# A change to a kernel

A Trainium2 kernel in raw Bass. Each change is traced through the code before it is run; then its result is given, and at the end why.

## The inputs

From the reference program:

~~~python
D_MODEL = 1024
BATCH = 1
SEQ = 2048
DEPTH = 2
DEC_BATCH = 8
DEC_SEQ = 16
PAST_LEN = 128
CHUNK = 64
N_PAST_CHUNKS = 8
PAST_BAND = N_PAST_CHUNKS * CHUNK
BAND = (N_PAST_CHUNKS + 1) * CHUNK
MIX_WIDTH = 3 * D_MODEL // 4
X_WIDTH = D_MODEL // 4
D_INNER = MIX_WIDTH + X_WIDTH
HD_A = 64
H_A = MIX_WIDTH // HD_A
REL_CLIP = 128
DK_B = 128
DV_B = 128
H_B = MIX_WIDTH // DK_B
H_X = 4
HD_X = X_WIDTH // H_X
N_MEM = 256
N_MIXERS = 2
N_A = (DEPTH + 1) // 2
N_B = DEPTH // 2
D_PROJ = 3 * MIX_WIDTH + X_WIDTH + D_INNER
EPS = 1e-6
NEG = -1e30
F32 = jnp.float32
kernel_name = 'hybrid_streaming_encoder_step'
_drawn_inputs = setup_inputs
def setup_inputs(seed: int = 0) -> dict:
    key = jax.random.key(seed)
    ks = jax.random.split(key, 18)
    band_len = min(PAST_BAND, PAST_LEN)
    def nrm(k, shape, s=1.0):
        return s * jax.random.normal(k, shape, F32)
    return {
        'x_prompt': nrm(ks[0], (BATCH, SEQ, D_MODEL)),
        'x_sample': nrm(ks[1], (DEC_BATCH, DEC_SEQ, D_MODEL)),
        'cache_a_k': nrm(ks[2], (N_A, DEC_BATCH, band_len, H_A, HD_A)),
        'cache_a_v': nrm(ks[3], (N_A, DEC_BATCH, band_len, H_A, HD_A)),
        'state_b': nrm(ks[4], (N_B, DEC_BATCH, H_B, DK_B, DV_B), 0.3),
        'cache_mem_k': nrm(ks[5], (DEPTH, DEC_BATCH, N_MEM, H_X, HD_X)),
        'cache_mem_v': nrm(ks[6], (DEPTH, DEC_BATCH, N_MEM, H_X, HD_X)),
        'mem_prompt': nrm(ks[7], (BATCH, N_MEM, D_MODEL)),
        'ln_g': 1.0 + nrm(ks[8], (DEPTH, D_MODEL), 0.02),
        'w_in': nrm(ks[9], (DEPTH, D_MODEL, D_PROJ), D_MODEL ** -0.5),
        'w_out': nrm(ks[10], (DEPTH, D_INNER, D_MODEL), D_INNER ** -0.5),
        'rel_bias_table': nrm(ks[11], (N_A, H_A, 2 * REL_CLIP + 1), 0.5),
        'lower_bounds': nrm(ks[12], (N_B, MIX_WIDTH)),
        'hgrn_norm_g': 1.0 + nrm(ks[13], (N_B, MIX_WIDTH), 0.02),
        'mem_norm_g': 1.0 + nrm(ks[14], (DEPTH, D_MODEL), 0.02),
        'w_mem_kv': nrm(ks[15], (DEPTH, D_MODEL, 2 * X_WIDTH), D_MODEL ** -0.5),
        'final_g': 1.0 + nrm(ks[16], (D_MODEL,), 0.02),
    }
def setup_inputs(seed=0):
    import zlib
    import numpy as np
    out = dict(_drawn_inputs(seed))
    spreads = {}
    factors = {'hgrn_norm_g': 6.024, 'mem_norm_g': 2.773, 'final_g': 2.858}
    for name, (base, spread) in spreads.items():
        noise = np.random.default_rng([zlib.crc32(name.encode()), seed]).standard_normal(out[name].shape)
        drawn = base * np.exp(spread * noise) if base else spread * noise
        out[name] = __import__('jax').numpy.asarray(drawn.astype(out[name].dtype))
    for name, factor in factors.items():
        out[name] = (out[name] * factor).astype(out[name].dtype)
    return out
~~~

## The kernel

This version passes the check below. Parts that the changes do not touch are left out, as marked.

~~~python
from contextlib import ExitStack
import concourse.bass as bass
from concourse import mybir
F32 = mybir.dt.float32
F32R = mybir.dt.float32r
U32 = mybir.dt.uint32
ALU = mybir.AluOpType
ACT = mybir.ActivationFunctionType
AX_X = mybir.AxisListType.X
P = 128
D = 1024
KD = D // P
# ... lines 13 to 19 left out
HA, HD = 12, 64
HX = 4
NMEM = 256
# ... lines 23 to 25 left out
BAND = 640
# ... lines 27 to 95 left out
        self.sem, self.loads = sem(name), []
# ... lines 97 to 112 left out
class Early:
    COUNT, TILES = 5, [TS, 0, 1, 2, 3]
# ... lines 115 to 121 left out
        self.ss, self.ms, self.rs = small
        self.neg_half = neg_half
        self.s_in = [sem(f"np_in{i}") for i in range(self.COUNT)]
        self.s_sq, self.s_ms, self.s_rs, self.s_xn = (sem(f"np_{n}") for n in ("sq", "ms", "rs", "xn"))
# ... lines 126 to 144 left out
class Opening:
    RING = 5
# ... lines 147 to 161 left out
        self.s_ldq, self.s_ldv, self.s_ldg = (sem(f"pb_{n}0") for n in ("ldq", "ldv", "ldg"))
        self.s_raw, self.s_val = ([sem(f"pb_{n}{i}") for i in range(3)] for n in ("raw", "val"))
        self.bias = far("pb_bias", [P, HA, BAND])
# ... lines 165 to 174 left out
        for part, at in ((half, 511), (new, 639)):
# ... lines 176 to 184 left out
        for at, to, src, done in ((0, self.raw[0], part(mk, 0, 0), self.s_raw[0]), (1, self.raw[1], part(mk, 0, 1), self.s_raw[0]),
                                  (2, self.vspare[:, 0], part(mv, 0, 0), self.s_val[0]),
                                  (3, self.vspare[:, 1], part(mv, 0, 1), self.s_val[0]),
                                  (4, self.late[0], part(mk, 1, 0), self.s_raw[1]), (5, self.late[1], part(mk, 1, 1), self.s_raw[1]),
                                  (6, self.vspare[:, 2], part(mv, 1, 0), self.s_val[1]),
                                  (7, self.q[:], cols(GQ, MG), self.s_ldq), (8, self.xq[:], cols(GX, 2), self.s_ldq),
# ... lines 191 to 196 left out
class Sample:
# ... lines 198 to 222 left out
    def step(self, nc, dve, i):
        m, two = 1 << (i - 1), self.two
        if i == 1:
            dve.wait_ge(self.s_q1, 1)
        else:
            dve.wait_ge(self.s_st, i - 1)
            dve.wait_ge(self.s_ca, i - 1)
        n = MIX // (2 * m)
        tot = two(self.tm[m], 1)
        nc.vector.tensor_tensor(two(self.qm[2 * m], m)[:, :, 1], two(self.qm[m], m)[:, :, 1],
                                tot[:, :, 0].to_broadcast([P, n, m]), ALU.mult)
        nc.vector.tensor_tensor(two(self.km[2 * m], m)[:, :, 0], two(self.km[m], m)[:, :, 0],
                                tot[:, :, 1].to_broadcast([P, n, m]), ALU.mult)
        nc.vector.tensor_tensor(self.tm[2 * m].unsqueeze(2), tot[:, :, 0], tot[:, :, 1], ALU.mult).then_inc(self.s_st, 1)
# ... lines 237 to 245 left out
class Halves:
# ... lines 247 to 268 left out
    def width(p):
# ... lines 270 to 291 left out
    def low(self, nc, dve, p, j):
# ... lines 293 to 295 left out
class Terms:
# ... lines 297 to 299 left out
    ON_DVE, ON_POOL = (0, 1, 3), (5, 6)
# ... lines 301 to 343 left out
    def add(self, nc, eng, step):
# ... lines 345 to 350 left out
        on, done = (nc.vector, self.s_dve) if j in self.ON_DVE else (nc.gpsimd, self.s_pool)
# ... lines 352 to 378 left out
    def low(self, nc, dve, step):
# ... lines 380 to 385 left out
class Room:
    WIDE = 2 * (HALF + SHALF)
# ... lines 388 to 394 left out
        self.ss, self.ms, self.rs = (sb(f"pj{l}_{n}", [P, 4 * (PASSES - 1)]) for n in ("ss", "ms", "rs"))
class Chain:
    def __init__(self, eng, sem):
        self.eng, self.sem, self.n = eng, sem, 0
# ... lines 399 to 510 left out
def begin(nc, sem, sb_in, ps_in, v, x, w, x_of, keep):
# ... lines 512 to 514 left out
    RING, PIECES, PER = 5, 8, 2
    order = ["m0", "m1", TS, 0, 1, 2, 3]
    S_ALL = len(order)
# ... lines 518 to 522 left out
    s_sq, s_ms, s_rs, s_xn, s_tp, s_xT = (sem(f"bg_{n}") for n in ("sq", "ms", "rs", "xn", "tp", "xT"))
# ... lines 524 to 533 left out
        at = max(0, 2 * (s - 1))
# ... lines 535 to 538 left out
    with ExitStack() as ctx:
# ... lines 540 to 545 left out
        ss, ms, rs = (sb(f"bg_{n}", [P, S_ALL]) for n in ("ss", "ms", "rs"))
# ... lines 547 to 778 left out
def project(nc, l, sem, ps_in, v, x, w, x_of, proj, keep, room, early, samp, opening):
    ident, g_ln, neg_half = v["ident"], v["g_ln"], v["neg_half"]
    ALL, TILES = PASSES * STEPS, 4 * (PASSES - 1)
# ... lines 782 to 787 left out
    s_sq, s_ms, s_rs, s_xn, s_tp = (sem(f"pj{l}_{n}") for n in ("sq", "ms", "rs", "xn", "tp"))
# ... lines 789 to 796 left out
        at = (i - 1) % 2 * P + (SHALF if i < 3 else 0)
# ... lines 798 to 818 left out
    with ExitStack() as ctx:
# ... lines 820 to 828 left out
        WIDE, nat, out, sig, junk, ss, ms, rs = (
# ... lines 830 to 856 left out
        with nc.Block() as block:
# ... lines 858 to 1063 left out
            def _(dve):
# ... lines 1065 to 1132 left out
                for t in range(ALL + 2 * TERMS):
# ... lines 1134 to 1153 left out
                    if p < PASSES - 1:
# ... lines 1155 to 1158 left out
                        if c in (1, 3, 5, 7) and j == 6:
                            dve.wait_ge(s_rs, i + 1)
                            nc.vector.tensor_scalar(nat[i % 2][:], nat[i % 2][:], rs[:, i:i + 1], None, ALU.mult).then_inc(s_xn, 1)
# ... lines 1162 to 1247 left out
class Next:
    MASKED, BLK = 6, P // 4
    ROWS, LATE_ROWS = (0, 1, 2, 3, 6, 7, 4, 5), (6, 7)
    def __init__(self, sem, sb):
# ... lines 1252 to 1258 left out
        self.s_ldt, self.s_ldv, self.s_ldq, self.s_ldg = (sem(f"hg_{n}") for n in ("ldt", "ldv", "ldq", "ldg"))
# ... lines 1260 to 1269 left out
    def load_gate(self, sp, proj, t):
        sp.dma_start(self.gate[:, 0:3], self.cols(proj, GG, 3, t)).then_inc(self.s_ldg, 16)
        sp.dma_start(self.gate[:, 4:7], self.cols(proj, GG + 3, 3, t)).then_inc(self.s_ldg, 16)
        sp.dma_start(self.gate[:, 3:KD:4], self.cols(proj, GG + MG, 2, t)).then_inc(self.s_ldg, 16)
def sample_mix(nc, sem, sb_in, sb_far_in, ps_in, v, o_s, woh, wol, wor, samp, ahead):
# ... lines 1275 to 1284 left out
    s_sc, s_mn, s_exp, s_xt, s_xp, s_pv = (sem(f"sm_{n}") for n in ("sc", "mn", "exp", "xt", "xp", "pv"))
    s_qz, s_kz, s_o, s_kv, s_dec, s_new = (sem(f"sm_{n}") for n in ("qz", "kz", "o", "kv", "dec", "new"))
    s_sq, s_ms, s_rs, s_rx, s_wh, s_wl, s_wlp = (sem(f"sm_{n}") for n in ("sq", "ms", "rs", "rx", "wh", "wl", "wlp"))
    with ExitStack() as ctx:
# ... lines 1289 to 1300 left out
        ssq, ms, rs = (sb(f"sm_{n}", [P, MG]) for n in ("ssq", "ms", "rs"))
        ind, par = (sb(f"sm_{n}", [P, 2]) for n in ("ind", "par"))
        offs = sb("sm_offs", [P, 512])
        pt = [sb(f"sm_pt{u}", [P, 512]) for u in range(HX)]
        mn, tot, rx = (sb(f"sm_{n}", [P, HX]) for n in ("mn", "tot", "rx"))
        qz = [sb(f"sm_qz{i}", [P, SB * P]) for i in range(2)]
        seen = sb("sm_se", [P, HX, 512])
        se = [seen[:, u] for u in range(HX)]
# ... lines 1309 to 1325 left out
        with nc.Block() as block:
# ... lines 1327 to 1348 left out
            def _(pool):
# ... lines 1350 to 1380 left out
                nc.gpsimd.tensor_tensor(rs[:], ms[:], neg_half[:, 0:MG], ALU.pow).then_inc(s_rs, 1)
# ... lines 1382 to 1384 left out
            def _(pe):
# ... lines 1386 to 1429 left out
                def turn(u):
                    pe.wait_ge(s_exp, u + 1)
                    if u >= 2:
                        pe.wait_ge(s_xp, u - 1)
                    for i in range(4):
                        ins = nc.tensor.transpose(TP[u % 2][:, i * P:(i + 1) * P], se[u][:, i * P:(i + 1) * P], ident[:])
                    ins.then_inc(s_xt, 1)
                def values(u):
# ... lines 1438 to 1441 left out
                    for qd in range(QUADS):
                        rows = slice(QR * qd, QR * (qd + 1))
                        for i in range(4):
                            ins = nc.tensor.matmul(OB[rows, col:col + HD], pt[u][:, i * P + QR * qd:i * P + QR * (qd + 1)],
# ... lines 1446 to 1459 left out
                def sums(h):
                    hs = slice(h * P, (h + 1) * P)
                    pe.wait_ge(s_kz, h + 1)
                    if h == 0:
                        pe.wait_ge(s_exp, HX)
# ... lines 1465 to 1513 left out
            def _(dve):
# ... lines 1515 to 1524 left out
                def least(u):
                    dve.wait_ge(s_sc, u + 1)
                    nc.vector.tensor_tensor_reduce(se[u][:], score_bank(u), offs[:], 1.0, 3e38, ALU.add, ALU.min,
# ... lines 1528 to 1570 left out
                for h in range(MG):
                    if h + 2 < MG:
                        spread_queries(h + 2)
                    if h == MG - 1:
                        dve.wait_ge(s_sq, MG)
                        nc.vector.tensor_scalar(ms[:], ssq[:], 1.0 / P, EPS, ALU.mult, ALU.add).then_inc(s_ms, 1)
                        dve.wait_ge(s_exp, HX)
                        nc.vector.reciprocal(rx[:], tot[:]).then_inc(s_rx, 1)
# ... lines 1579 to 1588 left out
                dve.wait_ge(s_rs, 1)
                for at, n in ((0, 4), (4, 2)):
                    cs = slice(at * P, (at + n) * P)
                    nc.vector.tensor_tensor(three(o_s[:, cs]), three(OB[:, cs]),
                                            rs[:, at:at + n].unsqueeze(2).to_broadcast([P, n, P]), ALU.mult)
            @block.scalar
            def _(act):
# ... lines 1596 to 1602 left out
                def exp(u):
                    act.wait_ge(s_mn, u + 1)
                    nc.scalar.activation(se[u][:], se[u][:], ACT.Exp, bias=mn[:, u:u + 1], scale=-1.0,
                                         accum_out=tot[:, u:u + 1]).then_inc(s_exp, 1)
                def probs(u):
                    act.wait_ge(s_xt, u + 1)
                    nc.scalar.copy(pt[u][:], TP[u % 2][:]).then_inc(s_xp, 1)
# ... lines 1610 to 1649 left out
def prompt_band(nc, l, sem, sb_in, sb_far_in, ps_in, v, early, opening):
    ident, proj, mem_kT, mem_v, seqmask = (v[n] for n in ("ident", "proj", "mem_kT", "mem_v", "seqmask"))
    PAIRS, RING, LOW = KD, Opening.RING, 3
    TILES = NT + 1
    U_ALL = TILES * PAIRS
    XP, QUADS, QR = HX // 2, 4, 32
    SWIDE = Opening.SWIDE
# ... lines 1657 to 1664 stand in the diff
    s_ldq, s_ldv, s_ldg = ([first, sem(f"pb_{n}1")] for n, first in (("ldq", opening.s_ldq), ("ldv", opening.s_ldv), ("ldg", opening.s_ldg)))
    s_raw = opening.s_raw + [sem(f"pb_raw{i}") for i in range(3, PAIRS)]
    s_val = opening.s_val + [sem(f"pb_val{i}") for i in range(3, PAIRS)]
    s_w = [sem(f"pb_w{k}") for k in range(KD)]
    s_pb1, s_pb2, s_vo = (sem(f"pb_{n}") for n in ("pb1", "pb2", "vo"))
# ... lines 1670 to 1672 left out
    with ExitStack() as ctx:
# ... lines 1674 to 1685 left out
        bias = opening.bias
# ... lines 1687 to 1692 left out
        gt = [opening.gate, sb("pb_gate1", [P, KD, P])]
        xt = [sb(f"pb_x{i}", [P, D]) for i in range(2)]
        se = [[sb(f"pb_se{i}{h}", [P, BAND]) for h in range(2)] for i in range(2)]
        pt = [[sb(f"pb_pt{i}{h}", [P, BAND + (P if h else 8)]) for h in range(2)] for i in range(2)]
        mn = sb("pb_mn", [P, 4])
        warm = sb("pb_warm", [P, 1])
        tot = sb("pb_tot", [P, 4])
        rs = sb("pb_rs", [P, 4])
        par = sb("pb_par", [P, 2])
        rb = [sb(f"pb_rb{i}", [P, P]) for i in range(2)]
        yh = [sb("pb_yh0", [P, KD, P], F32R), yh1]
        with ExitStack() as over:
            y = [sb_in(over)("pb_y0", [P, KD, P]), y1]
        yl = [sb("pb_yl0", [P, KD, P], F32R), yl1]
# ... lines 1707 to 1733 left out
        def tiles_of(T, p):
            if T == 0:
                return 4 if p < XP else 3
            return min(T, RING) if p < MG else NMEM // P
        def low_of(n):
            return min(LOW, (n + 1) // 2)
        def step(u):
            return divmod(u, PAIRS)
# ... lines 1742 to 1747 left out
        def gate_loads(job):
            return 16 * (job // 2 + 1) + (16 if job % 2 == 0 else 0)
        def sum_of(job, half):
            return SC[0][:, 0:512] if (job, half) == (NT, 1) else OP[:]
        def turned_to(u, h):
            return TP if u < PAIRS or u % 2 and h else SC[h]
# ... lines 1754 to 1756 left out
        def deferred(u):
            return u % 2 == 0 and u > PAIRS and not is_cross(*step(u))
        def scores_at(u, h, first, count):
            if u < PAIRS:
# ... lines 1761 to 1765 left out
        staged = gt[1][:, 0:MG].rearrange("p g n -> p (g n)")
        with nc.Block() as block:
            @block.sync
            def _(sp):
# ... lines 1770 to 1778 left out
                def load_values(T):
                    wait(sp, s_tv, T)
                    sp.dma_start(tT[:], cols(GV, MG, T)).then_inc(s_ldv[T % 2], 16)
                def load_gate(job):
                    wait(sp, s_y, 2 * job - 2)
                    sp.dma_start(gt[job % 2][:], cols(GG, KD, job)).then_inc(s_ldg[job % 2], 16)
# ... lines 1785 to 1805 left out
                def band_bias(part, s_in):
                    sp.dma_start(bias[:, :, part], bass.AP(v["ext"].tensor, P - 1 + part.start,
                                                           [[767, P], [P * 768, HA], [1, part.stop - part.start]])).then_inc(s_in, 16)
                def store_values(T):
                    sp.wait_ge(s_va, T + 1)
                    sp.wait_ge(s_vd, T + 1)
# ... lines 1812 to 1846 left out
                sp.wait_ge(s_sc, 2 * (PAIRS - 1))
# ... lines 1848 to 1856 left out
                for T in range(2, TILES):
                    sp.wait_ge(s_sc, 2 * PAIRS * (T - 1))
                    load_queries(T)
                    load_values(T)
                    if T > RING:
                        sp.wait_ge(s_sc, 2 * (PAIRS * (T - 1) + MG))
                    load_keys(T)
                    if T == 2:
                        sp.wait_ge(s_min, 2 * PAIRS)
# ... lines 1866 to 1870 left out
                sp.wait_ge(s_min, 2 * (PAIRS * NT + MG))
# ... lines 1872 to 1877 left out
                for i in range(4):
                    sp.wait_ge(s_tka, i + 2)
                    sp.wait_ge(s_tkd, i + 2)
                    sp.dma_start(v["a_k_prompt"][0, 0, i * P:(i + 1) * P].rearrange("p h d -> p (h d)"),
                                 (pt[i][1][:] if i < 2 else q[i - 2][:].rearrange("p g n -> p (g n)"))).then_inc(s_ko, 16)
                sp.wait_ge(s_xadd, 2 * NT + 2)
# ... lines 1884 to 1886 left out
            def _(pool):
                def store(job):
                    pool.wait_ge(s_xadd, 2 * job + 2)
                    pool.dma_start(v["x_mid"][tile_of(job)], xt[job % 2][:]).then_inc(s_stx[job % 2], 16)
                def spread(u):
                    at = 2 * (u % 2)
                    pool.wait_ge(s_rs, u + 1)
# ... lines 1894 to 1919 stand in the diff
            @block.tensor
            def _(pe):
                def keys_turn(p, r):
                    n = rounds_before(p) + r
                    if r == 0:
# ... lines 1925 to 1932 left out
                def scores_sample(u, p):
                    done = rounds_before(p + 1)
                    pe.wait_ge(s_kea, (done + 1) // 2)
                    pe.wait_ge(s_ked, done // 2)
# ... lines 1937 to 1956 left out
                def scores(u):
# ... lines 1958 to 1965 left out
                    if u == PAIRS:
                        pe.wait_ge(s_min, 2 * u)
                    elif u > PAIRS + 1:
                        pe.wait_ge(s_eva, 2 * u - 1 - u % 2)
                        pe.wait_ge(s_evd, 2 * u - 1 - u % 2)
                        if p == 0:
                            pe.wait_ge(s_va, T + 1)
                            pe.wait_ge(s_vd, T + 1)
# ... lines 1974 to 1979 left out
                    n = tiles_of(T, p)
                    at, edge = 0, 1 if u % 2 else 4
                    while at < n:
                        slot = (T + 1 - n + at) % RING
                        size = min(2, n - at, RING - slot, edge - at if at < edge else 2)
                        if u % 2 == 0 and u > PAIRS and at == edge:
                            pe.wait_ge(s_eva, 2 * u)
                            pe.wait_ge(s_evd, 2 * u)
                        for h in range(2):
# ... lines 1989 to 1991 left out
                            done = (at == 0 and deferred(u - 1)) + (at + size == n and not deferred(u))
                            if done:
                                ins.then_inc(s_sc, done)
                        at += size
                def turn(u, h):
                    T, p = step(u)
                    n = tiles_of(T, p)
# ... lines 1999 to 2005 stand in the diff
                    elif u % 2 == 0:
                        pe.wait_ge(s_exp if is_cross(T, p) else s_min, 2 * u + 3)
                    elif h == 0 and u % 2:
                        pe.wait_ge(s_eva, 2 * u - 1)
                        pe.wait_ge(s_evd, 2 * u - 1)
                    if u == 0 and h == 0:
                        pe.wait_ge(s_tka, 1)
                        pe.wait_ge(s_tkd, 1)
                    if T == 0 and p == MG + 1 and h == 0:
                        pe.wait_ge(s_va, 2)
                        pe.wait_ge(s_vd, 2)
# ... lines 2017 to 2023 stand in the diff
                    ins.then_inc(s_tp, 1)
                def values_sample(p):
                    pt_of = pt[p % 2]
                    slot = p % 4 * P
                    pe.wait_ge(s_val[p], 16 * (len(VALS[p]) + (1 if p == 1 else 0)))
# ... lines 2029 to 2051 left out
                def values(u):
                    T, p = step(u)
                    n = tiles_of(T, p)
                    pe.wait_ge(s_eva, 2 * u + 2)
                    pe.wait_ge(s_evd, 2 * u + 2)
                    if p % 4 == 0:
                        wait(pe, s_y, 2 * T + p // 4)
# ... lines 2059 to 2062 left out
                    for i in range(n):
                        for h in range(2):
# ... lines 2065 to 2070 left out
                            ins = nc.tensor.matmul(OB[rows, slot], val, pt[u % 2][h][:, i * P:(i + 1) * P],
# ... lines 2072 to 2078 left out
                def turn_values(T):
                    pe.wait_ge(s_ldv[T % 2], 16 * (T // 2 + 1))
                    wait(pe, s_eva, 2 * (PAIRS * (T - 1) + MG + 1))
                    wait(pe, s_evd, 2 * (PAIRS * (T - 1) + MG + 1))
                    turn_six(TP if T < 2 else SC[1], lambda g: tT[:, g]).then_inc(s_tv, 1)
                def turn_keys(n, T):
                    slot = T % RING
                    if n == 0:
                        pe.wait_ge(s_ldk[0], 16)
                        pe.wait_ge(s_va, 1)
                        pe.wait_ge(s_vd, 1)
                    else:
                        pe.wait_ge(s_eva, 2 * U_ALL)
                        pe.wait_ge(s_evd, 2 * U_ALL)
# ... lines 2093 to 2095 left out
                def project(job, first, last):
                    for n in range(first, last):
                        c, part = divmod(n, 3)
                        half, k = divmod(c, KD)
                        if part == 0 and k == 0 and (job, half) != (NT, 1):
                            wait(pe, s_xadd, 2 * job + half)
                        if part == 0 and k % 4 == 0:
                            pe.wait_ge(s_yh, 2 * job + k // 4 + 1)
                        if part == 2 and k % 4 == 0:
                            pe.wait_ge(s_yl, 2 * job + k // 4 + 1)
# ... lines 2106 to 2108 left out
                        ins = nc.tensor.matmul(sum_of(job, half), (yl if part == 2 else yh)[job % 2][:, k],
                                               (wol if part == 1 else woh)[:, group_of(job, k), cs],
                                               start=(k == 0 and part == 0), stop=(k == KD - 1 and part == 2))
                        if k == KD - 1 and part == 2:
                            ins.then_inc(s_op, 1)
# ... lines 2114 to 2123 left out
                for p in range(PAIRS):
                    turn(p, 0)
                    if 0 < p < PAIRS - 2:
                        keys_turn(p + 2, 0)
                    scores(p + 1)
                    turn(p, 1)
                    if p + 2 < PAIRS:
                        keys_turn(p + 2, 1)
                    if p == MG:
                        turn_values(1)
                    values(p)
# ... lines 2135 to 2141 stand in the diff
                    turn(u, 1)
                    project(T - 1, 6 * p + 3 + lead, 6 * p + 6 + lead)
                    turn(u + 1, 0)
                    project(T - 1, 6 * p + 6 + lead, 6 * p + 9)
                    if p == MG and T < NT:
                        turn_values(T + 1)
                    turn(u + 1, 1)
                    project(T - 1, 6 * p + 9, 6 * p + 12)
                    if u + 2 < U_ALL:
# ... lines 2151 to 2159 left out
            def _(dve):
                def low_min(u, h):
                    T, p = step(u)
                    at = 2 * (u % 2) + h
                    dve.wait_ge(s_sc, 2 * u + h + 1)
                    n = tiles_of(T, p)
                    if is_cross(T, p):
                        nc.vector.tensor_reduce(mn[:, at:at + 1], scores_at(u, h, u % 2, n), AX_X, ALU.min).then_inc(s_min, 1)
                        return
                    if sampled_cross(T, p):
                        add = offs
                    elif T == 0:
                        if p == XP and h == 0:
                            dve.wait_ge(s_sb, 32 * SB)
                        add = bias[:, 2 * (p - XP) + h, 0:SWIDE]
                    else:
                        if p == 0 and h == 0 and T <= 2:
                            dve.wait_ge(s_bias, T)
                        add = bias[:, 2 * p + h, (RING - n) * P:]
                    nc.vector.tensor_tensor_reduce(se[u % 2][h][:, 0:n * P], scores_at(u, h, 0, n), add, 1.0, 3e38, ALU.add, ALU.min,
                                                   mn[:, at:at + 1]).then_inc(s_min, 1)
                def inverse(u):
                    at = 2 * (u % 2)
                    dve.wait_ge(s_exp, 2 * u + 2)
                    nc.vector.reciprocal(rs[:, at:at + 2], tot[:, at:at + 2]).then_inc(s_rs, 1)
                def high(u, h):
                    T, p = step(u)
# ... lines 2187 to 2195 stand in the diff
                        ins = nc.vector.memset(pt[u % 2][h][:, BAND:BAND + 1], 0.0)
                    ins.then_inc(s_evd, 1)
                def keys_high(p, r):
                    n = rounds_before(p) + r
                    dve.wait_ge(s_kt, n + 1)
# ... lines 2201 to 2207 left out
                def values_high(T):
                    dve.wait_ge(s_tv, T + 1)
                    if T == RING:
                        dve.wait_ge(s_vo, 16)
                    nc.vector.tensor_copy(vring[:, T % RING, 384:MIX], (TP if T < 2 else SC[1])[:, 512:896]).then_inc(s_vd, 1)
# ... lines 2213 to 2220 left out
                def gate(job, b):
                    wait(dve, s_op, 2 * job - 2)
# ... lines 2223 to 2225 left out
                    nc.vector.tensor_tensor(y_of(y, job, b), OB[:], gt[job % 2][:, 4 * b:4 * b + 4].rearrange("p k n -> p (k n)"),
                                            ALU.mult).then_inc(s_y, 1)
                def low_part(job, b):
                    dve.wait_ge(s_yh, 2 * job + b + 1)
                    nc.vector.tensor_tensor(y_of(yl, job, b), y_of(y, job, b),
                                            yh[job % 2][:, 4 * b:4 * b + 4].bitcast(F32).rearrange("p k n -> p (k n)"),
                                            ALU.subtract).then_inc(s_yl, 1)
                def add(job, half):
                    dve.wait_ge(s_op, 2 * job + half + 1)
                    dve.wait_ge(s_ldx[job % 2], 16 * (job // 2 + 1))
                    cs = slice(half * 512, half * 512 + 512)
                    nc.vector.tensor_tensor(xt[job % 2][:, cs], xt[job % 2][:, cs], sum_of(job, half), ALU.add).then_inc(s_xadd, 1)
# ... lines 2238 to 2244 left out
                low_min(0, 0)
                low_min(0, 1)
# ... lines 2247 to 2249 left out
                for p in range(PAIRS):
                    high(p, 0)
                    inverse(p)
                    if p == 4:
                        low_part(0, 0)
                    low_min(p + 1, 0)
                    high(p, 1)
                    low_min(p + 1, 1)
                    if p + 2 < PAIRS:
# ... lines 2259 to 2261 left out
                    if p % 4 == 3:
                        dve.wait_ge(s_pv, p + 1)
                        dve.wait_ge(s_gr, p + 1)
                        gate(0, p // 4)
                    if p == MG:
# ... lines 2267 to 2277 stand in the diff
                    high(u + 1, 0)
                    if p == MG and T < NT:
                        values_high(T + 1)
                    if u == PAIRS:
                        weights_low(6)
                    high(u + 1, 1)
                    if p % 4 == 0:
                        low_part(T - 1 if p == 0 else T, 1 - p // 4)
                    else:
                        add(T - 1, p // 4)
                    if u + 2 < U_ALL:
# ... lines 2289 to 2300 stand in the diff
                    keys_out_high(i + 1, pt[i][1][:] if i < 2 else q[i - 2][:].rearrange("p g n -> p (g n)"))
                    early.mean(nc, dve, i)
                    if i:
                        early.scale(nc, dve, i - 1)
                    if i == 2:
                        add(NT, 0)
                early.scale(nc, dve, 3)
                early.mean(nc, dve, 4)
                early.scale(nc, dve, 4)
                add(NT, 1)
            @block.scalar
            def _(act):
                def exp(u, h):
# ... lines 2314 to 2320 stand in the diff
                    nc.scalar.activation(se[u % 2][h][:, 0:n], src, ACT.Exp, bias=mn[:, at:at + 1], scale=-1.0,
                                         accum_out=tot[:, at:at + 1]).then_inc(s_exp, 1)
                def low(u, h):
                    T, p = step(u)
                    at = low_of(tiles_of(T, p)) * P
                    act.wait_ge(s_tp, 2 * u + h + 1)
                    nc.scalar.copy(pt[u % 2][h][:, 0:at], turned_to(u, h)[:, 0:at]).then_inc(s_eva, 1)
# ... lines 2328 to 2334 left out
                        ins = nc.scalar.copy(kring[:, 2 * r:2 * r + 2, turned_half(p)], TURN[n % 3].rearrange("p (a n) -> p a n", a=2))
                    ins.then_inc(s_kea, 1)
                def values_low(T):
                    act.wait_ge(s_tv, T + 1)
                    if T == RING:
                        act.wait_ge(s_vo, 16)
# ... lines 2341 to 2348 stand in the diff
                    act.wait_ge(s_w[k], 16)
                    nc.scalar.copy(woh[:, k], wraw[:, k]).then_inc(s_wh, 1)
                def y_high(job, b):
                    act.wait_ge(s_y, 2 * job + b + 1)
                    if job >= 2:
                        act.wait_ge(s_op, 2 * job - 2)
# ... lines 2355 to 2357 left out
                    nc.scalar.copy(yh[job % 2][:, 4 * b:4 * b + 4].rearrange("p k n -> p (k n)"), y_of(y, job, b)
                                   ).then_inc(s_yh, 1)
# ... lines 2360 to 2368 left out
                for p in range(PAIRS):
                    low(p, 0)
                    if p + 2 < PAIRS:
# ... lines 2372 to 2374 left out
                    low(p, 1)
# ... lines 2376 to 2381 left out
                exp(PAIRS + 1, 0)
                exp(PAIRS + 1, 1)
                for u in range(PAIRS, U_ALL, 2):
                    T, p = step(u)
                    low(u, 0)
                    low(u, 1)
                    if u == PAIRS:
                        weights_high(6)
                    low(u + 1, 0)
# ... lines 2391 to 2394 left out
                    low(u + 1, 1)
                    if u == PAIRS:
                        weights_high(7)
                    if u + 2 < U_ALL:
# ... lines 2399 to 2402 left out
                for i in range(4):
                    early.square(nc, act, i)
                    keys_out_low(i + 1, pt[i][1][:] if i < 2 else q[i - 2][:].rearrange("p g n -> p (g n)"))
                early.square(nc, act, 4)
        return s_stx
def prompt_hgrn(nc, l, sem, sb_in, ps_in, v, o_s, woh, wol, wor, ahead):
# ... lines 2409 to 2412 left out
    s_ldt, s_ldv, s_ldq, s_ldg = ahead.s_ldt, ahead.s_ldv, ahead.s_ldq, ahead.s_ldg
# ... lines 2414 to 2416 left out
    s_q1, s_st, s_ca, s_lv, s_cp, s_c6, s_c7, s_full, s_low = (
        sem(f"hg_{n}") for n in ("q1", "st", "ca", "lv", "cp", "c6", "c7", "full", "low"))
    s_tv, s_ia, s_id, s_kn, s_kna, s_knd, s_kv, s_state = (
        sem(f"hg_{n}") for n in ("tv", "ia", "id", "kn", "kna", "knd", "kv", "state"))
    s_hv, s_sq, s_ms, s_rs, s_o, s_ot, s_y, s_yh, s_yl = (
        sem(f"hg_{n}") for n in ("hv", "sq", "ms", "rs", "o", "ot", "y", "yh", "yl"))
    s_op, s_xadd, s_fsq, s_fms, s_frs, s_out = (sem(f"hg_{n}") for n in ("op", "xadd", "fsq", "fms", "frs", "out"))
    s_xs, s_mn, s_exp, s_inv, s_rb, s_xt, s_xa, s_xd, s_pv, s_gm = (
        sem(f"hg_{n}") for n in ("xs", "mn", "exp", "inv", "rb", "xt", "xa", "xd", "pv", "gm"))
    with ExitStack() as ctx:
        sb, ps = sb_in(ctx), ps_in(ctx)
        q, f, k, tT, gt, xq, masks = ahead.q, ahead.f, ahead.k, ahead.vT, ahead.gate, ahead.xq, ahead.own
# ... lines 2429 to 2438 left out
        se = sb("hg_se", [P, HX * NMEM])
        pt = sb("hg_pt", [P, HX * NMEM])
        mn, tot, rs = (sb(f"hg_{n}", [P, HX]) for n in ("mn", "tot", "rs"))
        rb = sb("hg_rb", [P, HX, HD])
# ... lines 2443 to 2447 left out
        yh = sb("hg_yh", [P, KD, P], F32R)
        yl = sb("hg_yl", [P, KD, P], F32R)
# ... lines 2450 to 2459 left out
        def two(a, width):
            return a[:].rearrange("p (n two m) -> p n two m", two=2, m=width)
# ... lines 2462 to 2478 left out
        with nc.Block() as block:
            @block.sync
            def _(sp):
                def load_values(t):
                    wait(sp, s_tv, t)
# ... lines 2484 to 2492 left out
                def load_gate(job):
                    sp.wait_ge(s_y, 2 * job)
# ... lines 2495 to 2516 left out
            def _(pool):
# ... lines 2518 to 2521 left out
                def power(t, c):
# ... lines 2523 to 2525 left out
                    nc.gpsimd.tensor_tensor(rs6[:, cs], ms[:, cs], neg_half[:, cs], ALU.pow).then_inc(s_rs, 1)
                def spread(t):
                    pool.wait_ge(s_inv, t + 1)
                    wait(pool, s_kn, 2 * t)
                    nc.gpsimd.tensor_copy(rb[:], rs[:].unsqueeze(2).to_broadcast([P, HX, HD])).then_inc(s_rb, 1)
# ... lines 2531 to 2541 left out
                def gate_sums(t):
                    pool.wait_ge(s_ldg, 48 * (t + 2))
                    for c in range(2):
                        pool.wait_ge(s_knd if c else s_kna, t + 1)
                        nc.gpsimd.tensor_tensor(gt[:, 4 * c + 3], gt[:, 4 * c + 3], knat[:, c, 384:512], ALU.mult).then_inc(s_gm, 1)
# ... lines 2547 to 2566 left out
            def _(pe):
                def claim(t, what):
                    n = place_of[t, what]
                    if n >= 3:
                        t0, before = owner[n - 3]
                        if isinstance(before, tuple):
# ... lines 2573 to 2575 left out
                            else:
                                pe.wait_ge(s_exp, HX * t0 + 2 * (c + 1))
# ... lines 2578 to 2609 left out
                def turn_values(t):
# ... lines 2611 to 2614 left out
                    else:
                        pe.wait_ge(s_y, 2)
# ... lines 2617 to 2619 left out
                    ins.then_inc(s_tv, 1)
# ... lines 2621 to 2633 left out
                def project(job, first, last):
                    for c in range(first, last):
                        half, s = divmod(c, KD)
                        to = sum_of(job, half)
                        if s == 0:
                            wait(pe, s_xadd, 2 * job if job == JOBS - 1 else 2 * job + half)
                        if s % 4 == 0:
                            pe.wait_ge(s_yh, 2 * job + s // 4 + 1)
                        cs = slice(half * 512, half * 512 + 512)
                        g = GROUPS[s]
                        nc.tensor.matmul(to[:], yh[:, s], woh[:, g, cs], start=(s == 0), stop=False)
                        nc.tensor.matmul(to[:], yh[:, s], wol[:, g, cs], start=False, stop=False)
                        if s % 4 == 0:
                            pe.wait_ge(s_yl, 2 * job + s // 4 + 1)
                        ins = nc.tensor.matmul(to[:], yl[:, s], woh[:, g, cs], start=False, stop=(s == KD - 1))
                        if s == KD - 1:
                            ins.then_inc(s_op, 1)
# ... lines 2651 to 2659 left out
                def cross_turn(t):
                    pe.wait_ge(s_y, 2 * t + 2)
                    for c in range(2):
                        pe.wait_ge(s_exp, HX * t + HX)
# ... lines 2664 to 2677 left out
                def turn_keys(t):
                    pe.wait_ge(s_st, STEPS * t + STEPS)
                    pe.wait_ge(s_ca, STEPS * t + STEPS)
                    pe.wait_ge(s_rb, t + 1)
# ... lines 2682 to 2758 left out
            def _(dve):
# ... lines 2760 to 2763 left out
                def norm(t, c):
                    dve.wait_ge(s_rs, 2 * t + c + 1)
# ... lines 2766 to 2775 left out
                def gate(job, c):
                    dve.wait_ge(s_ot, 2 * job + c + 1)
                    dve.wait_ge(s_ldg, 48 * (job + 1))
                    g = gt[:, 4 * c:4 * c + 4].rearrange("p k n -> p (k n)")
                    if job == 0:
                        nc.vector.tensor_tensor(y[c][:], TP[:, 512 * c:512 * c + 512], g, ALU.mult).then_inc(s_y, 1)
# ... lines 2782 to 2784 left out
                    nc.vector.tensor_tensor(y[c][:, 384:512], OB[c][:, 384:512], g[:, 384:512], ALU.mult).then_inc(s_y, 1)
                def low_part(job, c):
                    dve.wait_ge(s_yh, 2 * job + c + 1)
                    nc.vector.tensor_tensor(yl[:, 4 * c:4 * c + 4].rearrange("p k n -> p (k n)"), y[c][:],
                                            yh[:, 4 * c:4 * c + 4].bitcast(F32).rearrange("p k n -> p (k n)"),
                                            ALU.subtract).then_inc(s_yl, 1)
                def add(job, half):
                    dve.wait_ge(s_op, 2 * job + half + 1)
                    dve.wait_ge(s_ldx[job % 2], 16 * (job // 2 + 1))
                    cs = slice(half * 512, half * 512 + 512)
                    nc.vector.tensor_tensor(xt[job % 2][:, cs], xt[job % 2][:, cs], sum_of(job, half)[:], ALU.add).then_inc(s_xadd, 1)
# ... lines 2796 to 2815 left out
                def step(t, i):
                    m = 1 << (i - 1)
                    if i == 1:
                        dve.wait_ge(s_q1, t + 1)
                        wait(dve, s_ca, STEPS * t)
                    else:
                        dve.wait_ge(s_st, STEPS * t + i - 1)
                        dve.wait_ge(s_ca, STEPS * t + i - 1)
                    n = MIX // (2 * m)
                    tot_m = two(tm[m], 1)
                    nc.vector.tensor_tensor(two(qm[2 * m], m)[:, :, 1], two(qm[m], m)[:, :, 1],
                                            tot_m[:, :, 0].to_broadcast([P, n, m]), ALU.mult)
                    nc.vector.tensor_tensor(two(km[2 * m], m)[:, :, 0], two(km[m], m)[:, :, 0],
                                            tot_m[:, :, 1].to_broadcast([P, n, m]), ALU.mult)
                    nc.vector.tensor_tensor(tm[2 * m][:].unsqueeze(2), tot_m[:, :, 0], tot_m[:, :, 1], ALU.mult).then_inc(s_st, 1)
# ... lines 2831 to 2849 left out
                def inverse(t):
                    dve.wait_ge(s_exp, HX * t + HX)
                    nc.vector.reciprocal(rs[:], tot[:]).then_inc(s_inv, 1)
# ... lines 2853 to 2927 left out
            def _(act):
# ... lines 2929 to 2937 left out
                def values(t):
                    act.wait_ge(s_tv, t + 1)
# ... lines 2940 to 2946 left out
                def probs(t):
                    for c in range(2):
                        act.wait_ge(s_xt, 2 * t + c + 1)
                        nc.scalar.copy(pt[:, 512 * c:512 * c + 512], TP[:, 512 * c:512 * c + 512]).then_inc(s_xd if c else s_xa, 1)
                def y_high(job, c):
                    act.wait_ge(s_y, 2 * job + c + 1)
# ... lines 2953 to 2955 left out
                def exp(t, c):
                    act.wait_ge(s_mn, 2 * t + c + 1)
                    wait(act, s_inv, t)
                    for g in range(2):
                        h = 2 * g + c
                        nc.scalar.activation(se[:, h * NMEM:(h + 1) * NMEM], SC[bank(t, ("x", c))][:, g * NMEM:(g + 1) * NMEM], ACT.Exp,
                                             bias=mn[:, h:h + 1], scale=-1.0, accum_out=tot[:, h:h + 1]).then_inc(s_exp, 1)
# ... lines 2963 to 3042 left out
~~~

## The check

Each version is built for the chip and then run in the instruction-level simulator with its race detector on. The run must end, and the outputs must be finite and agree with the reference within bounds. A version can fail by a data race, a semaphore race, a deadlock, NaN or inf, wrong values, a read of memory that it has not written, or a refusal by the build. The simulator fills memory that was never written with NaN and refuses most reads of bytes that still belong to an earlier tile.

## Change 1, to the kernel above

~~~diff
--- before.py
+++ after.py
@@ -1657,8 +1657,8 @@
     FIRST = (6, 0, 7, 1, 2, 3, 4, 5)
     s_sc, s_min, s_exp, s_rs, s_tp, s_eva, s_evd, s_pv, s_gr = (
         sem(f"pb_{n}") for n in ("sc", "min", "exp", "rs", "tp", "eva", "evd", "pv", "gr"))
-    s_tv, s_va, s_vd, s_y, s_yh, s_yl, s_op, s_xadd, s_bias, s_rb = (
-        sem(f"pb_{n}") for n in ("tv", "va", "vd", "y", "yh", "yl", "op", "xadd", "bias", "rb"))
+    s_tv, s_va, s_vd, s_y, s_yh, s_yl, s_op, s_xadd, s_bias, s_rb, s_nm = (
+        sem(f"pb_{n}") for n in ("tv", "va", "vd", "y", "yh", "yl", "op", "xadd", "bias", "rb", "nm"))
     s_kt, s_kea, s_ked, s_tk, s_tka, s_tkd, s_off, s_wl, s_wh = (
         sem(f"pb_{n}") for n in ("kt", "kea", "ked", "tk", "tka", "tkd", "off", "wl", "wh"))
     s_ldk, s_ldx = ([sem(f"pb_{n}{i}") for i in range(2)] for n in ("ldk", "ldx"))
@@ -1894,26 +1894,33 @@
                     wait(pool, s_tp, 2 * u - 2)
                     nc.gpsimd.tensor_copy(rb[u % 2][:].rearrange("p (h n) -> p h n", n=HD),
                                           rs[:, at:at + 2].unsqueeze(2).to_broadcast([P, 2, HD])).then_inc(s_rb, 1)
-                for u in range(U_ALL):
+                def normalise(u, h):
                     T, p = step(u)
-                    n = tiles_of(T, p)
+                    at, n = 2 * (u % 2) + h, tiles_of(T, p) * P
+                    pool.wait_ge(s_exp, 2 * u + h + 1)
+                    nc.gpsimd.tensor_scalar(se[u % 2][h][:, 0:n], se[u % 2][h][:, 0:n], tot[:, at:at + 1], None, ALU.divide
+                                            ).then_inc(s_nm, 1)
+                for u in range(PAIRS):
+                    n = tiles_of(0, u)
                     spread(u)
-                    if p == 0:
-                        pool.wait_ge(s_ldg[T % 2], gate_loads(T))
+                    if u == 0:
+                        pool.wait_ge(s_ldg[0], gate_loads(0))
                     pool.wait_ge(s_evd, 2 * u + 2)
-                    nc.gpsimd.tensor_tensor(gt[T % 2][:, p], gt[T % 2][:, p], pt[u % 2][1][:, n * P:(n + 1) * P], ALU.mult
+                    nc.gpsimd.tensor_tensor(gt[0][:, u], gt[0][:, u], pt[u % 2][1][:, n * P:(n + 1) * P], ALU.mult
                                             ).then_inc(s_gr, 1)
-                    if T == 0 and p == 5:
+                    if u == 5:
                         pool.wait_ge(s_pb1, 16)
                         pool.wait_ge(s_gr, u + 1)
                         nc.gpsimd.memset(bias[0:64, :, BAND - CHUNK:], BIG).then_inc(s_bias, 1)
                         pool.wait_ge(s_bias, 1)
+                for u in range(PAIRS, U_ALL):
+                    T, p = step(u)
+                    for h in range(2):
+                        normalise(u, h)
                     if T == 1 and p == MG:
                         pool.wait_ge(s_pb2, 16)
-                        pool.wait_ge(s_gr, u + 1)
                         nc.gpsimd.memset(bias[64:P, :, 0:CHUNK], BIG).then_inc(s_bias, 1)
-                        pool.wait_ge(s_bias, 2)
-                    if T and p == PAIRS - 1:
+                    if p == PAIRS - 1:
                         store(T - 1)
                 for t in range(early.COUNT):
                     early.root(nc, pool, t)
@@ -1999,7 +2006,10 @@
                     low = low_of(n)
                     done = 2 * u + h
                     to = turned_to(u, h)
-                    pe.wait_ge(s_exp, done + 1)
+                    if T:
+                        pe.wait_ge(s_nm, done - 2 * PAIRS + 1)
+                    else:
+                        pe.wait_ge(s_exp, done + 1)
                     if T == 0:
                         wait(pe, s_eva, done)
                         wait(pe, s_evd, done)
@@ -2017,7 +2027,7 @@
                     for i in range(n):
                         at = i * P if i < low else 512 + (i - low) * P
                         ins = nc.tensor.transpose(to[:, at:at + P], se[u % 2][h][:, i * P:(i + 1) * P], ident[:])
-                    if h:
+                    if h and T == 0:
                         pe.wait_ge(s_rb, u + 1)
                         at = 512 + (n - low) * P
                         ins = nc.tensor.transpose(to[:, at:at + P], rb[u % 2][:], ident[:])
@@ -2135,7 +2145,7 @@
                 scores(PAIRS + 1)
                 for u in range(PAIRS, U_ALL, 2):
                     T, p = step(u)
-                    lead = 3 if p == 0 and T > 1 else 0
+                    lead = 3 if p or T > 1 else 0
                     project(T - 1, 6 * p, 6 * p + lead)
                     turn(u, 0)
                     project(T - 1, 6 * p + lead, 6 * p + 3 + lead)
@@ -2187,9 +2197,9 @@
                     n = tiles_of(T, p)
                     low = low_of(n)
                     dve.wait_ge(s_tp, 2 * u + h + 1)
-                    if h:
+                    if h and u < PAIRS + 2:
                         wait(dve, s_gr, u - 1)
-                    width = (n - low + h) * P
+                    width = (n - low + (h if T == 0 else 0)) * P
                     if width:
                         ins = nc.vector.tensor_copy(pt[u % 2][h][:, low * P:low * P + width], turned_to(u, h)[:, 512:512 + width])
                     else:
@@ -2267,11 +2277,9 @@
                         values_high(1)
                 low_min(PAIRS + 1, 0)
                 low_min(PAIRS + 1, 1)
-                inverse(PAIRS)
                 for u in range(PAIRS, U_ALL, 2):
                     T, p = step(u)
                     high(u, 0)
-                    inverse(u + 1)
                     high(u, 1)
                     if u == PAIRS:
                         weights_low(5)
@@ -2289,12 +2297,11 @@
                         for v in (u + 2, u + 3):
                             low_min(v, 0)
                             low_min(v, 1)
-                        inverse(u + 2)
                     if u == PAIRS:
                         weights_low(7)
                     if p % 4 == 2:
                         dve.wait_ge(s_pv, u + 2)
-                        dve.wait_ge(s_gr, u + 2)
+                        dve.wait_ge(s_ldg[T % 2], gate_loads(T))
                         gate(T, p // 4)
                 low_part(NT, 1)
                 for i in range(4):
@@ -2314,7 +2321,7 @@
                     T, p = step(u)
                     at = 2 * (u % 2) + h
                     act.wait_ge(s_min, 2 * u + h + 1)
-                    if u >= 2:
+                    if 2 <= u < PAIRS + 2:
                         act.wait_ge(s_rs, u - 1)
                     n = tiles_of(T, p) * P
                     src = scores_at(u, h, u % 2, NMEM // P) if is_cross(T, p) else se[u % 2][h][:, 0:n]
@@ -2341,8 +2348,6 @@
                     nc.scalar.copy(vring[:, T % RING, 0:384], (TP if T < 2 else SC[1])[:, 0:384]).then_inc(s_va, 1)
                 def keys_out_low(n, dst):
                     act.wait_ge(s_tk, n + 1)
-                    if n:
-                        act.wait_ge(s_gr, U_ALL)
                     nc.scalar.copy(dst[:, 0:384], TP[:, 0:384]).then_inc(s_tka, 1)
                 def weights_high(i):
                     k = FIRST[i]
~~~

### Trace

1. Hunks in order.
- A semaphore `s_nm` is added.
- Pool: rows `u < PAIRS` keep `spread` and the gate product. For `u >= PAIRS`, `normalise` divides `se[u % 2][h]` in place by `tot`. The second `bias` memset loses a wait on each side.
- PE `turn`: waits on `s_nm` for T>=1, and drops the `rb` transpose there.
- PE loop: `lead` becomes 3 whenever p>0.
- DVE `high`: narrower width, and the `s_gr` wait only for u<PAIRS+2.
- DVE loop: three `inverse` calls go, and `gate` waits on `s_ldg`.
- ACT `exp`: the `s_rs` wait only for 2<=u<10.
- ACT `keys_out_low`: the `s_gr` wait goes.

2. Counts of `s_nm`. Pool runs u=8 h=0, u=8 h=1, u=9 and so on, giving 1, 2, 3. PE waits `done - 2 * PAIRS + 1`: u=8,h=0 gives 1; u=9,h=1 gives 4; the last u gives 2(U_ALL-8), exactly the total. `normalise` waits `s_exp` at 2u+h+1, the increment of exp(u,h). The counts meet.

3. Operands. `se` and `tot` are SBUF and F32, and `tot[:, at:at + 1]` is a [P,1] scalar. `n` is tiles times 128, the same width that `exp` writes: 128 at T=1,p=0, 640 from T=5, 256 for cross rows. No PSUM operand reaches Pool. Elementwise work is allowed there; the Trainium skill does not say whether `divide` is accepted, and Pool already runs `pow`. This remains a small build risk.

4. Does anything overwrite `se` before PE reads the quotient? low_min(10,h) writes `se[0][h]`. On DVE it follows high(8,h), which waited `s_tp` 2*8+h+1. That transpose waited `s_nm`. A cross exp writes `se` after `s_min`, which follows the same chain. The division is therefore finished and read.

5. `tot` and `mn` once had `inverse` between uses. exp(10,0) overwrites `tot[:, 0]`, which normalise(8,0) reads. exp(10,0) waits `s_min` 21, from low_min(10,0), after high(8,0), after `s_nm` 1. `mn[:, 0]` is rewritten by low_min(10,0), after the same chain through `s_exp` 17. Both are ordered. For u=8 and u=9, exp still waits `s_rs` 7 and 8. `inverse(p)` for p=0..7 supplies exactly 8, so no wait starves there.

6. The `s_gr` total is now 8. `high` at u=8,h=1 wants 7, and at u=9,h=1 wants 8: met. At u=10 DVE has already observed 8. Pool reads `pt[.][1]` only at n*P with n=4 or 3, columns 512:640 or 384:512. ACT `low` writes at most 0:384, and `keys_out_low` writes `dst[:, 0:384]`. Neither overlaps Pool's old reads. The DVE half of keys_out follows those observations, and `turn_keys` stands behind all `values` on PE, so the `pt` reads by matmuls are done too.

7. Width at T=1,p=0: n=1, low=1, width 0, so the branch is now also taken at h=1. It writes `pt[1-or-0][1][:, 640:641]`; that tile has 768 columns. `values` reads only i<n tiles, i=0. No undefined column enters. At T=5, n=5, low=3, width 256: columns 384:640, matching transposes i=3,4 at 512 and 640 of `to`.

8. Arithmetic. Formerly the gate carried 1/sum for each head row. At T>=1 the gate is raw and the probabilities carry the quotient before transposition. T=0 keeps both `rb` and the product. The factor is applied once in each row.

9. Gate data. gate(T,0) at p=2 waits `s_ldg[T % 2]` at `gate_loads(T)`: T=1 gives 16, T=2 gives 48, T=3 gives 32. Job T+2's load waits `s_y` 2T+2, after both gate reads of job T, so no later increment can satisfy this wait. For T=2 into `gt[0]`, `s_y` 2 means DVE had waited `s_gr` 4 and 8, so Pool's writes are done.

10. `lead` on a middle trip, p=2: project 12..15, turn, 15..18, turn, 18..21, turn, an empty range 21..21, turn, 21..24. Contiguous, and the four trips cover 48. Could n=12 or 14 wait for something behind turn(u,0)? They need `s_yh` and `s_yl` 2job+2. low_part(T-1,1) is issued on DVE at p=0, before p=2's `high`. At p=4, n=24 needs `s_xadd` 2job+1, from add(T-1,0) at p=2, which needs n=23, already issued. weights_low(7) and weights_high(7) run in trip u==PAIRS. No cycle appears.

11. Pool at u=14 waits `s_pb2` before normalise(15,0), so turn(15,0) and turn_values(2) now stand behind that DMA. SP in its T=2 trip waits `s_sc` 16. load_values(2) waits `s_tv` 2, and turn_values(1) made it 2 in the p=6 trip of T=0. Then comes `s_min` 16. None needs u=15. The bodies of load_queries, load_keys and lines 1866-1870 are left out.

12. Bias. T=2 waits `s_bias` 2. Pool waited 1 before issuing the second increment, so the count is unambiguous.

13. `store(T-1)` at p=7 waits `s_xadd` 2(T-1)+2. The add needs n=47, after turn of p=7,h=1, whose two normalisations precede the store on Pool. No cycle there.

14. PSUM. In `turn`, `s_nm` implies the old `s_exp`. The old `s_rb` wait came only before the last transpose, and for even u at T>=1 it also told PE that DVE had passed low_min(u+1,1). Afterwards turn(u+1,0) waits `s_evd` 2u+1, from high(u,0), later on DVE than that low_min. For even u,h=1 the earlier transposes never had the `s_rb` ordering; the scores layout that would show the banks is left out, and those transposes keep equivalent waits. TP at odd u,h=1 follows `s_eva` and `s_evd` 2u-1, past the readers of u-2.

15. Weighing. No printed line gives a fault. The riskiest new access is Pool's in-place write of `se` beside the next low_min and exp; it is closed by `pe.wait_ge(s_nm, done - 2 * PAIRS + 1)` followed by `dve.wait_ge(s_tp, 2 * u + h + 1)`. Residual doubts are `divide` on Pool and hidden SP waits ahead of `s_pb2`. The forecast is a pass.

Verdict before the run: it passes the check (chance of passing: 79 in 100).

### Result

The version was refused by the build.

~~~text
AssertionError: tensor_scalar on nc.gpsimd: op0=divide and op1=bypass must each be one of bypass, add, subtract, mult, max, min, is_equal, is_gt, is_ge, is_le, is_lt, the Pool engine's TENSOR_SCALAR op set (neuron-cc: NCC_IXCG966 "Instruction engine check failed (Pool)"; a bit-vector op pair is a Vector-engine-only form there, NCC_IBIR766). not_equal and the bit-vector ops run on nc.vector.tensor_scalar; divide, pow, mod and abs_max on neither engine's tensor_scalar
  line 470, in hybrid_encoder: s_stx = prompt_band(nc, 0, sem_band, sb_in, sb_far_in, ps_in, locals(), early, opening)
  line 1886, in prompt_band: @block.gpsimd
  line 1919, in _: normalise(u, h)
  line 1901, in normalise: nc.gpsimd.tensor_scalar(se[u % 2][h][:, 0:n], se[u % 2][h][:, 0:n], tot[:, at:at + 1], None, ALU.divide
~~~

## Trying a fix

The build refuses Pool's `tensor_scalar` with op0=divide: its set has mult but no divide, and pow is barred there too. The call comes from `normalise(u, h)`, where the change added `tot[:, at:at + 1], None, ALU.divide`; op1=bypass is itself allowed. Step 3 left this open as a build risk, arguing from pow, which Pool runs through `tensor_tensor`. No other printed line divides. A repair must scale `se` by 1/tot using admitted operations. Raising `tot` to the power -0.5 and multiplying twice does this on Pool, whereas restoring `inverse` would return work to DVE. The root must land before it is read as a scalar. `s_rb` ends at 8 after the `PAIRS` spreads, so the root of (u, h) brings it to 2 * u + h - 7, a wait placed before the product.

~~~diff
--- before.py
+++ after.py
@@ -1899,6 +1899,8 @@
                     at, n = 2 * (u % 2) + h, tiles_of(T, p) * P
                     pool.wait_ge(s_exp, 2 * u + h + 1)
-                    nc.gpsimd.tensor_scalar(se[u % 2][h][:, 0:n], se[u % 2][h][:, 0:n], tot[:, at:at + 1], None, ALU.divide
-                                            ).then_inc(s_nm, 1)
+                    nc.gpsimd.tensor_tensor(tot[:, at:at + 1], tot[:, at:at + 1], early.neg_half[:, 0:1], ALU.pow).then_inc(s_rb, 1)
+                    pool.wait_ge(s_rb, 2 * u + h - 2 * PAIRS + PAIRS + 1)
+                    nc.gpsimd.tensor_scalar(se[u % 2][h][:, 0:n], se[u % 2][h][:, 0:n], tot[:, at:at + 1], tot[:, at:at + 1],
+                                            ALU.mult, ALU.mult).then_inc(s_nm, 1)
                 for u in range(PAIRS):
                     n = tiles_of(0, u)
~~~

Both products use mult, and pow stays on `tensor_tensor`, where Pool already runs it. `s_rb` reaches 9 at (8, 0), matching the wait; PE asks for at most 8, and Pool's `s_evd` wait of 16 puts that earlier. The next `exp` into `tot` stays behind `s_nm`. Sums are at least about one, so two roundings should stay within bounds. Risks are two pointer scalars on Pool, the left-out set-up of `neg_half`, and a hidden second fault in the change's dropped waits. Chance of passing: 76 in 100.

The patched version failed with a data race.

~~~text
RaceCondition: Serialization hazard (Pool instruction with Q7 core 4 writing SBUF partitions 64-79 then Pool instruction with Q7 core 0 writing SBUF partitions 64-79): the earlier instruction is Pool instruction #128 and engine Pool is only synchronized with Pool instructions through #127 when the current instruction issues; two Q7 cores both reading, or both writing, the same 16 SBUF partitions at the same time can corrupt data and hang the Pool engine (seen on trn2 hardware). Make the Pool engine wait for the earlier instruction's completion before it issues the current one.
Earlier instruction:
[cut]
~~~

### A second try, on top of the first

The first fault is gone: the build accepts the products. The run now shows a second fault that it hid. The message is cut before naming either instruction, but its order fits one printed place. `normalise(14, 1)` works on partitions from 0, so core 4 writes 64-79. `nc.gpsimd.memset(bias[64:P, :, 0:CHUNK], BIG)` starts at 64, so its core 0 writes 64-79. The change removed `pool.wait_ge(s_gr, u + 1)` between them, and `s_pb2` says nothing of Pool's last product. At u = 14, `s_nm` must reach 2 * (14 - 8) + 2 = 14. The other side has the same slip: the removed `pool.wait_ge(s_bias, 2)` kept the memset's core 0 apart from core 4 of the next instruction, now the root of (15, 0). Both sides need a wait.

~~~diff
--- before.py
+++ after.py
@@ -1922,5 +1922,7 @@
                     if T == 1 and p == MG:
                         pool.wait_ge(s_pb2, 16)
+                        pool.wait_ge(s_nm, 2 * (u - PAIRS) + 2)
                         nc.gpsimd.memset(bias[64:P, :, 0:CHUNK], BIG).then_inc(s_bias, 1)
+                        pool.wait_ge(s_bias, 2)
                     if p == PAIRS - 1:
                         store(T - 1)
~~~

Pool now finishes the product of (14, 1) before the memset, and the memset before the root of (15, 0). Both waits name increments that Pool has already issued, 14 on `s_nm` and 2 on `s_bias`, so neither can starve. The first half-partition memset starts at partition 0 and keeps its waits. What remains open is the rest of the run: later hazards in left-out lines, and the numerical bounds of the squared root. Chance of passing: 82 in 100.

The patched version passed the check.

The run confirms both repairs together in the simulator, numbers within bounds included; the patched version was not run on a chip. The patch cures both faults. The wait after the memset was not tested alone. For u >= PAIRS the patch keeps the reciprocal off DVE; there Pool gains one root for each u and h and waits for it before the product. The lines that fill `neg_half` are left out; that it holds -0.5 rests on its name and on the values that passed. The memset of `bias[0:64]` starts at partition 0 and needs no such mending.

## Why change 1 failed

The first fault rests on the builder's rule in the message: an operator is admitted per instruction and per engine. Before the change these rows met no division on Pool: `inverse` took the reciprocal on the Vector engine, and Pool only spread it and multiplied the gate.

The second fault has another rule. Pool's Q7 cores are counted from the operand's start partition, so a full-width instruction and one that starts at partition 64 give the same partitions to different cores. The Trainium skill's GPSIMD page adds that consecutive Pool instructions are no barrier between cores; by the message, Pool has to wait here for the earlier one's completion. Before the change, the `s_gr` wait at u + 1 and the `s_bias` wait at 2 enclosed the memset of `bias[64:P, :, 0:CHUNK]`. The change removed both and left full-width instructions on each side.

On a chip. The build refuses this version, so no program exists and nothing reaches a chip.

The trace in hindsight. Step 3 went wrong in ranking the risk: "Pool already runs `pow`. This remains a small build risk." A printed `pow` stands in `nc.gpsimd.tensor_tensor(rs[:], ms[:], neg_half[:, 0:MG], ALU.pow)`, a different instruction with its own operator set. The printed `tensor_scalar` calls of the passing kernel use only `ALU.mult` and `ALU.add`, its softmax inverses go through `nc.vector.reciprocal`, and `ALU.divide` appears nowhere in its printed lines. Step 15 named `divide` as a residual doubt, yet gave a pass. Its sentence "No printed line gives a fault" is false: the refused call and the memset without its two waits both stand in the printed diff.

Step 1 saw that the second `bias` memset "loses a wait on each side", and step 12 then asked only who reads `bias` and whether the count is unambiguous. It never compared the start partition of the memset, 64, with that of its Pool neighbours. The build hid this second fault. In the patched version both waits are back, the first of them on `s_nm`.

To carry over. When a change adds a `tensor_scalar` with a new ALU operator, check that operator against that instruction's own set on that engine; an operator seen in `tensor_tensor` on the same engine proves nothing. When a change drops a Pool engine's wait on its own work, compare the start partitions of the instructions on both sides: different starts can put two Q7 cores on the same partitions.
